# A change to a kernel

A Trainium2 kernel in Tile. Each change is traced through the code before it is run; then its result is given, and at the end why.

## The inputs

From the reference program:

~~~python
D_MODEL = 1024
BATCH = 1
SEQ = 512
DEPTH = 2
EPS = 1e-6
CONV_WIDTH = 3
A_HEADS = 8
A_HEAD_DIM = 64
A_WIDTH = A_HEADS * A_HEAD_DIM
POOL_WINDOWS = (2, 4, 8, 16)
B_GROUPS = len(POOL_WINDOWS)
B_GROUP_DIM = 128
B_WIDTH = B_GROUPS * B_GROUP_DIM
EVEN_IN = 3 * A_WIDTH + B_WIDTH
EVEN_MIX = A_WIDTH + B_WIDTH
CHUNK = 128
C_HEADS = 8
C_HEAD_DIM = 128
C_WIDTH = C_HEADS * C_HEAD_DIM
D_FF = 2816
N_EVEN = (DEPTH + 1) // 2
N_ODD = DEPTH // 2
kernel_name = "hybrid_conv_pool_sgu_trunk"
_drawn_inputs = setup_inputs
def setup_inputs(seed: int = 0) -> dict:
    key = jax.random.key(seed)
    ks = jax.random.split(key, 20)
    f32 = jnp.float32
    nrm = lambda k, shape, s: jax.random.normal(k, shape, f32) * s
    return {
        "x": nrm(ks[0], (BATCH, SEQ, D_MODEL), 1.0),
        "norm_mix": 1.0 + nrm(ks[1], (DEPTH, D_MODEL), 0.05),
        "norm_ffn": 1.0 + nrm(ks[2], (DEPTH, D_MODEL), 0.05),
        "final_norm": 1.0 + nrm(ks[3], (D_MODEL,), 0.05),
        "w_in_even": nrm(ks[4], (N_EVEN, D_MODEL, EVEN_IN), D_MODEL ** -0.5),
        "conv_a": nrm(ks[5], (N_EVEN, CONV_WIDTH, A_WIDTH), CONV_WIDTH ** -0.5),
        "w_pool": nrm(ks[6], (N_EVEN, B_GROUPS, B_GROUP_DIM, B_GROUP_DIM), B_GROUP_DIM ** -0.5),
        "pool_scale": 1.0 + nrm(ks[7], (N_EVEN, B_WIDTH), 0.1),
        "w_out_even": nrm(ks[8], (N_EVEN, EVEN_MIX, D_MODEL), EVEN_MIX ** -0.5),
        "w_in_odd": nrm(ks[9], (N_ODD, D_MODEL, 2 * C_WIDTH), D_MODEL ** -0.5),
        "sgu_norm": 1.0 + nrm(ks[10], (N_ODD, C_WIDTH), 0.05),
        "w_spatial": nrm(ks[11], (N_ODD, C_HEADS, CHUNK, CHUNK), CHUNK ** -0.5),
        "b_spatial": 1.0 + nrm(ks[12], (N_ODD, C_HEADS, CHUNK), 0.05),
        "w_out_odd": nrm(ks[13], (N_ODD, C_WIDTH, D_MODEL), C_WIDTH ** -0.5),
        "w_ffn_gate": nrm(ks[14], (DEPTH, D_MODEL, D_FF), D_MODEL ** -0.5),
        "w_ffn_up": nrm(ks[15], (DEPTH, D_MODEL, D_FF), D_MODEL ** -0.5),
        "conv_ffn": nrm(ks[16], (DEPTH, CONV_WIDTH, D_FF), CONV_WIDTH ** -0.5),
        "b_conv_ffn": nrm(ks[17], (DEPTH, D_FF), 0.02),
        "w_ffn_down": nrm(ks[18], (DEPTH, D_FF, D_MODEL), D_FF ** -0.5),
    }
def setup_inputs(seed=0):
    import zlib
    import numpy as np
    out = dict(_drawn_inputs(seed))
    spreads = {}
    factors = {'sgu_norm': 4.152, 'b_spatial': 2.868, 'b_conv_ffn': 5.152}
    for name, (base, spread) in spreads.items():
        noise = np.random.default_rng([zlib.crc32(name.encode()), seed]).standard_normal(out[name].shape)
        drawn = base * np.exp(spread * noise) if base else spread * noise
        out[name] = __import__('jax').numpy.asarray(drawn.astype(out[name].dtype))
    for name, factor in factors.items():
        out[name] = (out[name] * factor).astype(out[name].dtype)
    return out
~~~

## The kernel

This version passes the check below. Parts that the changes do not touch are left out, as marked.

~~~python
from contextlib import ExitStack
import concourse.bass as bass
import concourse.tile as tile
from concourse import mybir
from concourse._compat import with_exitstack
from concourse.masks import make_identity
F32 = mybir.dt.float32
F32R = mybir.dt.float32r
BF16 = mybir.dt.bfloat16
AF = mybir.ActivationFunctionType
ALU = mybir.AluOpType
PSUM = bass.MemoryType.PSUM
P = 128
D = 1024
S = 512
NK = D // P
NT = S // P
FF = 2816
NF = FF // P
EPS = 1e-6
WINDOWS = (2, 4, 8, 16)
PAD = 16
WARM = 8
LINE = 64
@with_exitstack
def tile_trunk(ctx: ExitStack, tc: tile.TileContext, x, norm_mix, norm_ffn, final_norm,
# ... lines 27 to 32 left out
    cp = ctx.enter_context(tc.tile_pool(name="cp", bufs=1))
    wp = ctx.enter_context(tc.tile_pool(name="wp", bufs=1))
    tp = ctx.enter_context(tc.tile_pool(name="tp", bufs=2))
    ps_mm = ctx.enter_context(tc.tile_pool(name="ps_mm", bufs=7, space=PSUM))
    ps_aux = ctx.enter_context(tc.tile_pool(name="ps_aux", bufs=1, space=PSUM))
    def mm_bank(name):
        return ps_mm.tile([P, 512], F32, tag="mm", name=name)
    def aux_bank(name):
        return ps_aux.tile([P, 512], F32, tag="aux", name=name)
    idle = tp.tile([P, 512], BF16, tag="rstd", name="idle")
# ... lines 43 to 46 left out
    ident = cp.tile([P, P], F32, name="ident")
    make_identity(nc, ident)
    small = cp.tile([P, LINE], F32, name="small")
    ones = small[:, :1]
    nc.gpsimd.memset(ones, 1.0)
    def params0():
        return params("0", [
            ("ca", conv_rows(conv_a[0]), 12), ("psc", rows_of(pool_scale[0]), 4),
            ("ffn", rows_of(norm_ffn[0]), NK), ("cf", conv_rows(conv_ffn[0]), 3 * NF),
            ("bf", rows_of(b_conv_ffn[0]), NF)])
    def params1():
        return params("1", [
            ("mix", rows_of(norm_mix[1]), NK), ("bsp", b_spatial[0], NK),
            ("ffn", rows_of(norm_ffn[1]), NK), ("cf", conv_rows(conv_ffn[1]), 3 * NF),
            ("bf", rows_of(b_conv_ffn[1]), NF)])
    inorder = tc.keep_in_program_order
    def behind(ins, first):
        if first is not None:
            tc.add_manual_dep(ins.ins, first.ins.name, mybir.DependencyInfo(
                mybir.DependencyClass.NoSync, mybir.DependencyReason.DATA), reason="order")
# ... lines 67 to 71 left out
    def params(layer, rows_, queue=nc.sync):
        rows = sum(n for _, _, n in rows_)
        pk = cp.tile([P, P], F32, tag="pk", bufs=1, name=f"pk{layer}")
        at, views = 0, {}
# ... lines 76 to 79 left out
        ps = aux_bank(f"prm_ps{layer}")
        nc.tensor.transpose(ps[:, :rows], pk[:rows, :], ident[:rows, :rows])
        sb = cp.tile([P, P], F32, tag="prm0" if layer == "0" else "prm1", name=f"prm{layer}")
        nc.vector.tensor_copy(sb[:, :rows], ps[:, :rows])
        def col(key, i):
            return sb[:, views[key] + i : views[key] + i + 1]
        return col
    def rows_of(ap):
        return ap.rearrange("(r p) -> r p", p=P)
    def conv_rows(ap):
        return ap.rearrange("w (r p) -> (w r) p", p=P)
    def fetch(src, a, b, name):
        raw = wp.tile([P, a, b], F32, tag="raw", bufs=4, name=f"raw_{name}")
        nc.sync.dma_start(raw, src)
        return raw, a, b, name
    def weights(src, a, b, name):
        return parts(*fetch(src, a, b, name))
    def summed(raw, a, b, name):
        hi = wp.tile([P, a, b], F32R, tag="whi", bufs=6, name=f"whi_{name}")
        lo = wp.tile([P, a, b], F32R, tag="wlo", bufs=6, name=f"wlo_{name}")
        nc.scalar.activation(lo, raw, AF.Copy, scale=-1.0)
        nc.gpsimd.dma_start(lo, raw, accum_op=ALU.add)
        nc.scalar.activation(hi, raw, AF.Copy)
        return hi, lo
    def parts(raw, a, b, name, after=(None, None)):
        hi = wp.tile([P, a, b], F32R, tag="whi", bufs=6, name=f"whi_{name}")
        lo = wp.tile([P, a, b], F32R, tag="wlo", bufs=6, name=f"wlo_{name}")
        behind(nc.scalar.activation(hi, raw, AF.Copy), after[1])
        behind(nc.vector.tensor_tensor(lo, raw, hi.bitcast(F32), ALU.subtract), after[0])
        return hi, lo
    def mm3(ps, lhs, rhs, start, stop):
        nc.tensor.matmul(ps, lhs[0], rhs[0], start=start, stop=False)
        nc.tensor.matmul(ps, lhs[0], rhs[1], start=False, stop=False)
        nc.tensor.matmul(ps, lhs[1], rhs[0], start=False, stop=stop)
    def group(name, outs, ks, lhs, rhs, tail, on_done, before=None, at_end=None):
        banks = {}
        head = max(0, len(ks) - tail)
        order = [(i, j) for i in range(head) for j in outs]
        order += [(i, j) for j in outs for i in range(head, len(ks))]
        at = -1
# ... lines 120 to 132 left out
    h = [cp.tile([P, S], F32, tag=f"h{k}", name=f"h{k}") for k in range(NK)]
    hg = [(cp.tile([P, S], F32R, name=f"hgh{k}"), cp.tile([P, S], F32R, name=f"hgl{k}"))
          for k in range(NK)]
    def hg_k(k):
        return hg[k][0], hg[k][1]
    class Norm:
        def __init__(self, name, gain):
            self.name, self.gain, self.n = name, gain, 0
            self.ssq = tp.tile([P, S], F32, tag="ssq", bufs=1, name=f"ssq_{name}")
        def add(self, k):
            g = self.gain(k)
            nc.scalar.activation(hg[k][0], h[k], AF.Copy, scale=g)
            nc.vector.scalar_tensor_tensor(hg[k][1], h[k], g, hg[k][0].bitcast(F32),
                                           op0=ALU.mult, op1=ALU.subtract)
            self.square(k)
        def square(self, k, order=lambda ins: ins):
            if self.n == 0:
                order(nc.scalar.activation(self.ssq, h[k], AF.Square))
            else:
                sq = tp.tile([P, S], F32, tag="sq", name=f"sq_{self.name}{k}")
                order(nc.scalar.activation(sq, h[k], AF.Square))
                nc.gpsimd.tensor_tensor(self.ssq, self.ssq, sq, ALU.add)
            self.n += 1
        def rstd_spread(self, order=lambda ins: ins):
            ps = aux_bank(f"ssr_{self.name}")
            for t in range(NT):
                order(nc.tensor.transpose(ps[:, t * P : (t + 1) * P],
                                          self.cols[:, t : t + 1].to_broadcast([P, P]), ident))
            r = tp.tile([P, S], F32, tag="rstd", name=f"rstd_{self.name}")
            nc.scalar.copy(r, ps)
            return r
        def rstd_cols(self, order=lambda ins: ins):
            ps = aux_bank(f"ssc_{self.name}")
            for t in range(NT):
                order(nc.tensor.matmul(ps[:, t : t + 1], self.ssq[:, t * P : (t + 1) * P],
                                       ones, start=True, stop=True))
            self.cols = inv_sqrt_cols(ps[:, :NT], NT, f"{self.name}c")
            return self.cols
    def work(key, n, name):
        if n == S:
            return tp.tile([P, S], F32, tag="sq", name=f"{key}_{name}")
        return tp.tile([P, LINE], F32, tag=key, bufs=1, name=f"{key}_{name}")[:, :n]
    def newton(ms, n, name, r):
        sd = work("sd", n, name)
        nc.scalar.activation(sd, ms, AF.Sqrt)
        nc.vector.reciprocal(r, sd)
        nc.vector.tensor_tensor(ms, ms, r, ALU.mult)
        nc.vector.scalar_tensor_tensor(ms, ms, -0.5, r, op0=ALU.mult, op1=ALU.mult)
    def inv_sqrt(r, ss, n, name):
        ms = work("ms", n, name)
        nc.vector.tensor_scalar(ms, ss, 1.0 / D, EPS, op0=ALU.mult, op1=ALU.add)
        newton(ms, n, name, r)
        nc.vector.scalar_tensor_tensor(r, ms, 1.5, r, op0=ALU.add, op1=ALU.mult)
    def inv_sqrt_cols(ss, n, name):
        r = tp.tile([P, LINE], F32, tag="rc", name=f"rc_{name}")[:, :n]
        inv_sqrt(r, ss, n, name)
        return r
    def split(pool, src, name, scale=1.0, tag="a", bufs=None):
        hi = pool.tile([P, S], F32R, tag=f"{tag}hi", bufs=bufs, name=f"{name}_hi")
        lo = pool.tile([P, S], F32R, tag=f"{tag}lo", bufs=bufs, name=f"{name}_lo")
        nc.scalar.activation(hi, src, AF.Copy, scale=scale)
        if isinstance(scale, float):
            nc.vector.tensor_tensor(lo, src, hi.bitcast(F32), ALU.subtract)
        else:
            nc.vector.scalar_tensor_tensor(lo, src, scale, hi.bitcast(F32),
                                           op0=ALU.mult, op1=ALU.subtract)
        return hi, lo
    def conv3(dst, src, w0, w1, w2):
        nc.vector.tensor_scalar_mul(dst, src[:, 0:S], w0)
        nc.vector.scalar_tensor_tensor(dst, src[:, 1 : S + 1], w1, dst, op0=ALU.mult, op1=ALU.add)
        nc.vector.scalar_tensor_tensor(dst, src[:, 2 : S + 2], w2, dst, op0=ALU.mult, op1=ALU.add)
    NPADDED = 3
    ROW = S + PAD
    rows3 = cp.tile([P, NPADDED * ROW + PAD], F32, name="rows3")
# ... lines 207 to 210 left out
    def padded_tile():
        turn[0] += 1
        return padded[turn[0] % NPADDED]
    def project(name, w, acts, ks, norm, before=None):
        for gi in range(2):
            c0 = gi * 512
# ... lines 217 to 223 left out
            def lhs(k, j):
                hi, lo, n = chunks[k]
                cs = slice(j * P, (j + 1) * P)
                return hi[:, n, cs], lo[:, n, cs]
            def done(j, ps):
                k = gi * 4 + j
                nc.vector.tensor_tensor(h[k], ps, h[k], ALU.add)
                if norm is not None:
                    norm.add(k)
            group(f"{name}{gi}", range(4), ks, lhs, lambda k, j: acts[k], 4, done,
                  before if gi == 0 else None)
    prm0 = prm1 = None
    def in_fetch(name, w, c0, k, n):
        return fetch(w[k * P : (k + n) * P, c0 : c0 + 512].rearrange("(k p) c -> p k c", p=P),
                     n, 512, f"{name}_{k}")
    def in_parts(chunks, k, raw, after=(None, None)):
        hi, lo = parts(*raw, after=after)
        for i in range(raw[1]):
            chunks[k + i] = hi[:, i, :], lo[:, i, :]
    def in_group(name, w, c0, lhs_is_weight, on_done, tail, chunks=None, before=None,
                 after=(None, None)):
        if chunks is None:
            chunks = {}
            for k in range(0, NK, 2):
                in_parts(chunks, k, in_fetch(name, w, c0, k, 2), after)
        def wt(k, j):
            cs = slice(j * P, (j + 1) * P)
            return chunks[k][0][:, cs], chunks[k][1][:, cs]
        def wt_wide(k, j):
            return chunks[k]
        def tokens(k, j):
            cs = slice(j * P, (j + 1) * P)
            return hg[k][0][:, cs], hg[k][1][:, cs]
        if lhs_is_weight:
            group(name, range(4), list(range(NK)), wt, lambda k, j: hg_k(k), tail, on_done, before)
        else:
            group(name, range(4), list(range(NK)), tokens, wt_wide, tail, on_done, before)
    def mixer0():
        nonlocal prm0
        w = w_in_even[0]
        with tc.tile_pool(name="m0", bufs=1) as mp:
# ... lines 265 to 268 left out
            def load(k, n):
                t = mp.tile([P, NT, n * P], F32, tag="four", bufs=5, name=f"xt{k}")
                nc.sync.dma_start(
                    t, x[:, k * P : (k + n) * P].rearrange("(t p) d -> p t d", p=P))
                for i in range(n):
                    xt[k + i] = t[:, :, i * P : (i + 1) * P]
                raws[k] = in_fetch("z", w, 1536, k, n)
            raws = {}
            fed = [None, None]
            def put_square(ins):
                fed[1] = inorder(ins)
            for k, n in ((0, 1), (1, 1), (2, 2), (4, 2)):
                load(k, n)
            def turn(k):
# ... lines 283 to 285 left out
                if k in raws:
                    raw, a, b, name = raws.pop(k)
                    hi = wp.tile([P, a, b], F32R, tag="whi", bufs=6, name=f"whi_{name}")
                    lo = wp.tile([P, a, b], F32R, tag="wlo", bufs=6, name=f"wlo_{name}")
# ... lines 290 to 305 left out
            def ahead(k):
                for i in (0, 1) if k == 0 else (k + 1,):
                    if i < NK:
                        turn(i)
            W = S + PAD
# ... lines 311 to 314 left out
            def z_copy(g, ps):
                zs[g] = mp.tile([P, S + LINE], F32, tag="z", bufs=2, name=f"z{g}")[:, :W]
                nc.gpsimd.memset(zs[g][:, :PAD], 0.0)
                nc.scalar.copy(zs[g][:, PAD:], ps)
            def z_done(g, ps):
                if g == 0:
                    norm.rstd_cols()
                elif g == 2:
                    rstd[0] = norm.rstd_spread()
                    z_pool(0)
                    z_pool(1)
                z_copy(g, ps)
                if g > 1:
                    z_pool(g)
            def z_pool(g):
# ... lines 330 to 332 left out
                while step < win:
                    s2 = mp.tile([P, S + LINE], F32, tag="zs", bufs=3, name=f"zs{g}_{step}")[:, :W]
# ... lines 335 to 338 left out
                pl = mp.tile([P, S], F32, tag="pl", bufs=2, name=f"pl{g}")
# ... lines 340 to 347 left out
            wpl = mp.tile([P, 4, P], F32, name="wpl")
            nc.sync.dma_start(wpl, w_pool[0].rearrange("g c d -> c g d"))
            wpl_hi = mp.tile([P, 4, P], F32R, name="wpl_hi")
            wpl_lo = mp.tile([P, 4, P], F32R, name="wpl_lo")
# ... lines 352 to 354 left out
            def c_done(j, ps):
                if j % 2 == 0:
                    ac["pair"] = mp.tile([P, 2, S], F32, tag="four", bufs=5, name=f"ac{j}")
                t = ac["pair"][:, j % 2, :]
                nc.vector.tensor_tensor(t, ps, rstd[0], ALU.mult)
                nc.gpsimd.tensor_tensor(t, t, rstd[0], ALU.mult)
                ac[j] = t
            in_group("ac", w, 512, True, c_done, 4, after=fed)
            cv = {}
            def v_done(j, ps):
                p = padded_tile()
                nc.vector.tensor_tensor(p[:, 2:], ps, ac[j], ALU.mult)
                if j % 2 == 0:
                    cv["pair"] = mp.tile([P, 2, S], F32, tag="four", bufs=5, name=f"cv{j}")
                t = cv["pair"][:, j % 2, :]
                conv3(t, p, *(prm0("ca", 4 * i + j) for i in range(3)))
                nc.gpsimd.tensor_tensor(t, t, rstd[0], ALU.mult)
                cv[j] = t
# ... lines 373 to 377 left out
            def b_done(j, ps):
                nc.vector.tensor_tensor(cv[j], ps, cv[j], ALU.mult)
                mix[j] = split(mp, cv[j], f"ya{j}", tag="mix", bufs=8)
            in_group("ab", w, 0, True, b_done, 4)
            nxt = Norm("f0", lambda k: prm0("ffn", k))
            project("oe", w_out_even[0], mix, [4, 5, 6, 7, 0, 1, 2, 3], nxt)
            return nxt
    PARTS = (((0, 2), 0, 2), ((4,), 2, 6), ((6, 8), 6, 10), ((10, 12), 10, 14),
             ((14, 16), 14, 18), ((18, 20), 18, 22))
    HALF = S // 2
    NP = NK // 2
    PAIRS = [k for i in range(NP) for k in (i, i + NP)]
    def ffn_weights(layer, f, order):
        cs = slice(f * P, (f + 2) * P)
        return {(key, half): fetch(
            (w_ffn_gate if key == "g" else w_ffn_up)[layer][half * 512 : (half + 1) * 512, cs]
            .rearrange("(k p) c -> p k c", p=P), 4, 256, f"{key}{layer}_{f}_{half}")
            for key, half in order}
    class Ffn:
        def __init__(self, layer, prm, norm, ap, sums):
            self.layer, self.prm, self.ap, self.acts = layer, prm, ap, {}
            self.norm, self.sums = norm, sums
            self.t23, self.t41 = {}, {}
            self.added = {"g": None, "u": None}
        def conv(self, t, ft):
            ap, prm, n = self.ap, self.prm, f"{self.layer}_{ft}"
            c = ap.tile([P, S], F32, tag="c", bufs=2, name=f"c{n}")
            nc.scalar.activation(c, t[:, 0:S], AF.Copy, scale=prm("cf", ft))
            for i in (1, 2):
                nc.vector.scalar_tensor_tensor(c, t[:, i : S + i], prm("cf", i * NF + ft), c,
                                               op0=ALU.mult, op1=ALU.add)
            return c
        def silu(self, c, ft):
            s = self.ap.tile([P, S], F32, tag="s", bufs=3, name=f"s{self.layer}_{ft}")
            nc.scalar.activation(s, c, AF.Silu, bias=self.prm("bf", ft))
            return s
        def act(self, ft, s):
            self.acts[ft] = split(self.ap, s, f"a{self.layer}_{ft}", tag="a", bufs=4)
        def pair_weights(self, f, order, by_dma=""):
            ch = {}
            for key, half in order:
                name = f"{key}{self.layer}_{f}_{half}"
                raw = wp.tile([P, 4, 2 * P], F32, tag="raw", bufs=4, name=f"raw_{name}")
                w = (w_ffn_gate if key == "g" else w_ffn_up)[self.layer][:, f * P : (f + 2) * P]
                w = w.rearrange("(h k p) c -> p h k c", h=2, p=P)
                for h_ in range(2):
                    nc.sync.dma_start(raw.rearrange("p (k h) c -> p h k c", h=2)[:, h_],
                                      w[:, h_, 2 * half : 2 * half + 2])
                ch[key, half] = (summed if key in by_dma else parts)(raw, 4, 2 * P, name)
            return ch
        def direct(self, f, normed, sets, ch, before=lambda i, j: None):
            layer = self.layer
            banks = {}
# ... lines 431 to 457 left out
        def normalize(self, kp):
            n, r = f"{self.layer}_{kp}", self.r
            x = self.ap.tile([P, 2, S], F32, tag="sum", bufs=3, name=f"x{n}")
            for i, k in enumerate((kp, kp + NP)):
                nc.vector.scalar_tensor_tensor(x[:, i, :], h[k], self.prm("ffn", k), r,
                                               op0=ALU.mult, op1=ALU.mult)
            def halves(dst, src):
                nc.scalar.activation(dst[0], src, AF.Copy)
                nc.vector.tensor_tensor(dst[1], src, dst[0].bitcast(F32), ALU.subtract)
            halves(hg[kp], x[:, 0, :])
            halves(hg[kp + NP], x[:, 1, :])
            b11, b12 = x[:, 0, :HALF], x[:, 0, HALF:]
            b21, b22 = x[:, 1, :HALF], x[:, 1, HALF:]
            t = self.ap.tile([P, 4, HALF], F32, tag="sum", bufs=3, name=f"t{n}")
            nc.vector.tensor_tensor(t[:, 1, :], b22, b12, ALU.subtract)
            nc.vector.tensor_tensor(t[:, 0, :], t[:, 1, :], b11, ALU.add)
            nc.vector.tensor_tensor(t[:, 3, :], b12, b11, ALU.subtract)
            nc.vector.tensor_tensor(t[:, 2, :], b21, t[:, 0, :], ALU.subtract)
            self.t23[kp] = self.sums(kp)
            t41 = self.ap.tile([P, 2, 2, HALF], F32R, name=f"t41_{n}")
            self.t41[kp] = t41[:, 0], t41[:, 1]
            for (hi, lo), src in ((self.t23[kp], t[:, :2, :]), (self.t41[kp], t[:, 2:, :])):
                if kp < 2:
                    halves((hi, lo), src)
                    continue
                nc.scalar.activation(lo, src, AF.Copy, scale=-1.0)
                nc.gpsimd.dma_start(lo, src, accum_op=ALU.add)
                nc.scalar.activation(hi, src, AF.Copy)
        def moving(self, product, kp):
            if product in (1, 2, 3):
                k = kp if product == 1 else kp + NP
                c = slice(HALF, S) if product == 3 else slice(0, HALF)
                return hg[k][0][:, c], hg[k][1][:, c]
            if product in (6, 7):
                return tuple(t[:, product - 6, :] for t in self.t23[kp])
            return tuple(t[:, {4: 0, 5: 1}[product], :] for t in self.t41[kp])
        BANK = {1: "a", 6: "a", 7: "a", 4: "a", 5: "e", 3: "e", 2: "b"}
        def multiply(self, banks, name, product, weights_):
            at = self.BANK[product]
            first = at not in banks
            if first:
                banks[at] = mm_bank(f"{name}{at}")
            ps = banks[at][:, :HALF]
            hi, lo = weights_
            for kp in range(NP):
                b_hi, b_lo = self.moving(product, kp)
                a_hi, a_lo = hi[:, kp, :], lo[:, kp, :]
                for l, r, end in ((a_hi, b_hi, False), (a_hi, b_lo, False),
                                  (a_lo, b_hi, kp == NP - 1)):
                    nc.tensor.matmul(ps, l, r, start=first, stop=end, skip_group_check=True)
                    first = False
            return ps
        def unit(self, name):
            return [wp.tile([P, 2, 4, P], F32R, tag=f"w{x}", bufs=6, name=f"w{x}_{name}")
                    for x in ("hi", "lo")]
        def halves(self, hi, lo, src):
            nc.scalar.activation(hi, src, AF.Copy)
            nc.vector.tensor_tensor(lo, src, hi.bitcast(F32), ALU.subtract)
        def both(self, f):
            layer, ap, n = self.layer, self.ap, f"{self.layer}_{f}"
            raws = ffn_weights(layer, f, [(key, half) for half in range(2) for key in "gu"])
            stat = {}
            def put(key, product, hi_lo, i):
                stat[key, product] = hi_lo[0][:, i], hi_lo[1][:, i]
            w = self.unit(f"a11_{n}")
# ... lines 523 to 525 left out
            for key in "gu":
                r0, r1 = raws[key, 0][0], raws[key, 1][0]
                s12, s34 = (ap.tile([P, 2, 4, P], F32, tag="sum", bufs=3, name=f"{x}{key}_{n}")
# ... lines 529 to 548 left out
            kept = ap.tile([P, 3, HALF], F32, tag="kept", bufs=1, name=f"kept{n}")
# ... lines 550 to 555 left out
            s, pending = {}, {}
            def after(key, product, ps):
                if (key, product) in dst:
                    nc.scalar.copy(dst[key, product], ps)
# ... lines 560 to 583 left out
            self.act(f, s[0])
        def hidden(self, f, before=lambda i, j: None):
            if f == 0:
                def first(i, j):
                    before(i, j)
                    if (i, j) == (1, 2):
                        self.norm.rstd_cols(inorder)
                    elif (i, j) == (2, 1):
                        self.r = self.norm.rstd_spread(inorder)
# ... lines 593 to 602 left out
    def ffn0(norm):
        nonlocal prm1
        with tc.tile_pool(name="f0", bufs=1) as ap:
            def sums(kp):
                return [ap.tile([P, 2, HALF], F32R, name=f"t23{i}_{kp}") for i in "hl"]
# ... lines 608 to 617 left out
    def mixer1(norm):
        w = w_in_odd[0]
        with tc.tile_pool(name="m1", bufs=1) as mp:
            g_bc = mp.tile([P, 1, D], F32, name="g_bc")
            nc.scalar.dma_start(g_bc, sgu_norm.rearrange("(o l) d -> o l d", o=1)
                                .to_broadcast([P, 1, D]))
            ws = mp.tile([P, NK, P], F32, tag="v", bufs=4, name="ws")
            nc.scalar.dma_start(ws, w_spatial[0].rearrange("h t s -> t h s"))
            nc.gpsimd.affine_select(out=ws, in_=ws, pattern=[[0, NK], [-1, P]],
                                    compare_op=ALU.is_ge, fill=0.0, base=0, channel_multiplier=1)
            wsT_hi = mp.tile([P, NK, P], F32R, name="wsT_hi")
            wsT_lo = mp.tile([P, NK, P], F32R, name="wsT_lo")
            def turn_spatial(k):
                if k not in (3, 4):
                    return
                q = k - 3
                ps = aux_bank(f"wst{q}")
                for i in range(4):
                    inorder(nc.tensor.transpose(ps[:, i * P : (i + 1) * P], ws[:, 4 * q + i, :],
                                                ident))
                hi = wsT_hi[:, 4 * q : 4 * q + 4, :]
                pv = ps.rearrange("p (h t) -> p h t", t=P)
                nc.scalar.activation(hi, pv, AF.Copy)
                nc.vector.tensor_tensor(wsT_lo[:, 4 * q : 4 * q + 4, :], pv, hi.bitcast(F32),
                                        ALU.subtract)
            rcol = []
            def r_of(t):
                if not rcol:
                    rcol.append(norm.rstd_cols())
                return rcol[0][:, t : t + 1]
            v = [mp.tile([P, D], F32, tag="v", bufs=4, name=f"v{t}") for t in range(NT)]
            ssv = mp.tile([P, 4, PAD], F32, name="ssv")[:, :, :NT]
            def v_done(half):
                def done(t, ps):
                    dst = v[t][:, half * 512 : (half + 1) * 512]
                    nc.scalar.activation(dst, ps, AF.Gelu, scale=r_of(t))
                    sq = tp.tile([P, S], F32, tag="sq", name=f"sqv{half}_{t}")
                    nc.scalar.activation(sq, dst, AF.Square, accum_out=ssv[:, half, t : t + 1])
                return done
            in_group("v0", w, 1024, False, v_done(0), 2, before=turn_spatial)
            in_group("v1", w, 1536, False, v_done(1), 4)
            nc.vector.tensor_tensor(ssv[:, 0, :], ssv[:, 0, :], ssv[:, 1, :], ALU.add)
            rv = inv_sqrt_cols(ssv[:, 0, :], NT, "v")
            vn = []
            for half in range(2):
                hi = mp.tile([P, NT, S], F32R, tag="vn", bufs=4, name=f"vnh{half}")
                lo = mp.tile([P, NT, S], F32R, tag="vn", bufs=4, name=f"vnl{half}")
                for t in range(NT):
                    src = v[t][:, half * 512 : (half + 1) * 512]
                    nc.scalar.activation(hi[:, t, :], src, AF.Copy, scale=rv[:, t : t + 1])
                    nc.vector.scalar_tensor_tensor(lo[:, t, :], src, rv[:, t : t + 1],
                                                   hi[:, t, :].bitcast(F32),
                                                   op0=ALU.mult, op1=ALU.subtract)
                vn.append((hi, lo))
            u, gt, mix = {}, {}, {}
            def u_done(half):
                u[half] = mp.tile([P, NT, S], F32, tag="u", bufs=2, name=f"u{half}")
                def done(t, ps):
                    nc.scalar.activation(u[half][:, t, :], ps, AF.Gelu, scale=r_of(t))
                return done
            def by_chunk(ap):
                return ap.rearrange("p (n c) -> p n c", c=P)
            def spatial(j):
                ps = mm_bank(f"sp{j}")
                cs = slice(j % 4 * P, (j % 4 + 1) * P)
                mm3(ps, (wsT_hi[:, j, :], wsT_lo[:, j, :]),
                    (vn[j // 4][0][:, :, cs], vn[j // 4][1][:, :, cs]), True, True)
                if j % 2 == 0:
                    gt["pair"] = mp.tile([P, 2, S], F32, tag="v", bufs=4, name=f"gt{j}")
                g = by_chunk(gt["pair"][:, j % 2, :])
                nc.vector.tensor_tensor(
                    g, by_chunk(ps),
                    g_bc[:, :, j * P : (j + 1) * P].to_broadcast([P, NT, P]), ALU.mult)
                gt[j] = g
            def gated(j):
                nc.vector.scalar_tensor_tensor(
                    gt[j], gt[j], prm1("bsp", j), u[j // 4][:, :, j % 4 * P : (j % 4 + 1) * P],
                    op0=ALU.add, op1=ALU.mult)
            def turned(j):
                half, i = j // 4, j % 4
                if i == 0:
                    mix["t", half] = [mp.tile([P, 4, S], F32R, tag="vn", bufs=4,
                                              name=f"mx{half}_{n}") for n in range(2)]
                ps = mm_bank(f"mT{j}")
                for t in range(NT):
                    nc.tensor.transpose(ps[:, t * P : (t + 1) * P], gt[j][:, t, :], ident)
                hi, lo = (x[:, i, :] for x in mix["t", half])
                nc.scalar.activation(hi, ps, AF.Copy)
                nc.vector.tensor_tensor(lo, ps, hi.bitcast(F32), ALU.subtract)
                mix[j] = hi, lo
            in_group("u0", w, 0, False, u_done(0), 4)
            for j in range(NK):
                spatial(j)
                if j < 4:
                    gated(j)
            def first_half(k):
                if 2 <= k < 6:
                    turned(k - 2)
            in_group("u1", w, 512, False, u_done(1), 4, before=first_half)
            for j in range(4, 8):
                gated(j)
            def second_half(k):
                if 1 <= k < 4:
                    for j in ((4,), (5,), (6, 7))[k - 1]:
                        turned(j)
            nxt = Norm("f1", lambda k: prm1("ffn", k))
            project("oo", w_out_odd[0], mix, list(range(NK)), nxt, before=second_half)
            return nxt
    def ffn1(norm):
        with tc.tile_pool(name="f1", bufs=1) as ap:
            def sums(kp):
                return [cp.tile([P, 2, HALF], F32R, tag=f"h{k}", name=f"t23_{k}")
                        for k in (kp, kp + NP)]
            ffn = Ffn(1, prm1, norm, ap, sums)
            acts = ffn.acts
            y = [ap.tile([P, D], F32, name=f"y{t}") for t in range(NT)]
            ssf = ap.tile([P, NT, PAD], F32, name="ssf")[:, :, :2]
            def turn_residual(t, half):
                ps = mm_bank(f"hT{t}_{half}")
                for i in range(4):
                    nc.tensor.transpose(ps[:, i * P : (i + 1) * P],
                                        h[half * 4 + i][:, t * P : (t + 1) * P], ident)
                nc.scalar.copy(y[t][:, half * 512 : (half + 1) * 512], ps)
            def before(i, j):
                if i < 2:
                    turn_residual(j, i)
            for groups, a, b in PARTS:
# ... lines 745 to 747 left out
                if last:
                    fin = wp.tile([P, D], F32, tag="raw", bufs=4, name="fin")
# ... lines 750 to 757 left out
                def lhs(ft, j):
                    ts_ = slice((j // 2) * P, (j // 2 + 1) * P)
                    return acts[ft][0][:, ts_], acts[ft][1][:, ts_]
                def rhs(ft, j):
                    c = slice((j % 2) * 512, (j % 2 + 1) * 512)
                    return ch[ft][0][:, 0, c], ch[ft][1][:, 0, c]
                yf = {}
                def done(j, ps):
                    t, half = j // 2, j % 2
                    dst = y[t][:, half * 512 : (half + 1) * 512]
                    nc.vector.tensor_tensor(dst, ps, dst, ALU.add)
                    if not last:
                        return
                    sq = tp.tile([P, S], F32, tag="sq", name=f"sqf{j}")
                    ss = ssf[:, t, half : half + 1]
                    nc.scalar.activation(sq, dst, AF.Square, accum_out=ss)
                    yf[half] = ap.tile([P, S], F32, tag="s", bufs=3, name=f"yf{j}")
                    nc.vector.tensor_tensor(yf[half], dst, fin[:, half * 512 : (half + 1) * 512],
                                            ALU.mult)
                    if half == 0:
                        nc.vector.tensor_scalar(ss, ss, 1.0 / D, EPS, op0=ALU.mult, op1=ALU.add)
                        return
                    ms = ssf[:, t, 0:1]
                    nc.vector.scalar_tensor_tensor(ms, ss, 1.0 / D, ms, op0=ALU.mult, op1=ALU.add)
                    r = tp.tile([P, LINE], F32, tag="rc", name=f"rc_fin{t}")[:, :1]
                    sd = work("sd", 1, f"fin{t}")
                    nc.scalar.activation(sd, ms, AF.Sqrt)
                    nc.vector.reciprocal(r, sd)
                    nc.vector.scalar_tensor_tensor(ms, ms, r, r, op0=ALU.mult, op1=ALU.mult)
                    nc.vector.tensor_scalar(ms, ms, -0.5, 1.5, op0=ALU.mult, op1=ALU.add)
                    nc.vector.tensor_tensor(r, r, ms, ALU.mult)
                    lo, hi = (y[t][:, c * 512 : (c + 1) * 512] for c in range(2))
                    nc.vector.tensor_scalar(lo, yf[0], r, None, op0=ALU.mult)
                    nc.scalar.activation(hi, yf[1], AF.Copy, scale=r)
                    nc.sync.dma_start(out[t * P : (t + 1) * P, :512], lo)
                    nc.scalar.dma_start(out[t * P : (t + 1) * P, 512:], hi)
                group8(f"dn{a}", list(range(a, b)), lhs, rhs, 4, done)
    def group8(name, ks, lhs, rhs, tail, on_done):
        banks = {}
        head = max(0, len(ks) - tail)
        order = [(i, j) for i in range(head) for j in range(8)]
        order += [(i, j) for j in range(8) for i in range(head, len(ks))]
        for i, j in order:
            if j not in banks:
                banks[j] = mm_bank(f"{name}_{j}") if j < 7 else aux_bank(f"{name}_{j}")
            mm3(banks[j], lhs(ks[i], j), rhs(ks[i], j), i == 0, i == len(ks) - 1)
            if i == len(ks) - 1:
                on_done(j, banks[j])
# ... lines 806 to 809 left out
_INS = ["x", "norm_mix", "norm_ffn", "final_norm", "w_in_even", "conv_a", "w_pool", "pool_scale",
        "w_out_even", "w_in_odd", "sgu_norm", "w_spatial", "b_spatial", "w_out_odd", "w_ffn_gate",
        "w_ffn_up", "conv_ffn", "b_conv_ffn", "w_ffn_down"]
_OUTS = [((1, 512, 1024), "float32")]
def kernel(**inputs):
# ... lines 815 to 821 left out
    for name in _INS:
        a = _np.ascontiguousarray(inputs[name])
        arrays[f"in_{name}_dram"] = a
        args.append(nc.dram_tensor(f"in_{name}_dram", a.shape, _mybir.dt.from_np(a.dtype),
                                   kind="ExternalInput").ap())
    for i, (shape, dtype) in enumerate(_OUTS):
        dt = _mybir.dt.from_np(_np.dtype(dtype))
        args.append(nc.dram_tensor(f"out_{i}_dram", shape, dt, kind="ExternalOutput").ap())
# ... lines 830 to 834 left out
~~~

## The check

Each version is built for the chip and then run in the instruction-level simulator with its race detector on. The run must end, and the outputs must be finite and agree with the reference within bounds. A version can fail by a data race, a semaphore race, a deadlock, NaN or inf, wrong values, a read of memory that it has not written, or a refusal by the build. The simulator fills memory that was never written with NaN and refuses most reads of bytes that still belong to an earlier tile. Tile gives a tile its slot at its first write; tiles of one tag take their slots in the order in which the code first writes them, while other ready work may be reordered; a deadlock over slots is found when the kernel is built.

## Change 1, to the kernel above

~~~diff
--- before.py
+++ after.py
@@ -387,6 +387,20 @@
     HALF = S // 2
     NP = NK // 2
     PAIRS = [k for i in range(NP) for k in (i, i + NP)]
+    BANK = {1: "a", 6: "a", 7: "a", 4: "a", 5: "e", 3: "e", 2: "b"}
+    def multiply(banks, name, product, left, right):
+        at = BANK[product]
+        first = at not in banks
+        if first:
+            banks[at] = mm_bank(f"{name}{at}")
+        ps = banks[at][:, :HALF]
+        for kp in range(NP):
+            (a_hi, a_lo), (b_hi, b_lo) = left(kp), right(kp)
+            for l, r, end in ((a_hi, b_hi, False), (a_hi, b_lo, False),
+                              (a_lo, b_hi, kp == NP - 1)):
+                nc.tensor.matmul(ps, l, r, start=first, stop=end, skip_group_check=True)
+                first = False
+        return ps
     def ffn_weights(layer, f, order):
         cs = slice(f * P, (f + 2) * P)
         return {(key, half): fetch(
@@ -491,22 +505,10 @@
             if product in (6, 7):
                 return tuple(t[:, product - 6, :] for t in self.t23[kp])
             return tuple(t[:, {4: 0, 5: 1}[product], :] for t in self.t41[kp])
-        BANK = {1: "a", 6: "a", 7: "a", 4: "a", 5: "e", 3: "e", 2: "b"}
         def multiply(self, banks, name, product, weights_):
-            at = self.BANK[product]
-            first = at not in banks
-            if first:
-                banks[at] = mm_bank(f"{name}{at}")
-            ps = banks[at][:, :HALF]
             hi, lo = weights_
-            for kp in range(NP):
-                b_hi, b_lo = self.moving(product, kp)
-                a_hi, a_lo = hi[:, kp, :], lo[:, kp, :]
-                for l, r, end in ((a_hi, b_hi, False), (a_hi, b_lo, False),
-                                  (a_lo, b_hi, kp == NP - 1)):
-                    nc.tensor.matmul(ps, l, r, start=first, stop=end, skip_group_check=True)
-                    first = False
-            return ps
+            return multiply(banks, name, product, lambda kp: (hi[:, kp, :], lo[:, kp, :]),
+                            lambda kp: self.moving(product, kp))
         def unit(self, name):
             return [wp.tile([P, 2, 4, P], F32R, tag=f"w{x}", bufs=6, name=f"w{x}_{name}")
                     for x in ("hi", "lo")]
@@ -621,45 +623,143 @@
             g_bc = mp.tile([P, 1, D], F32, name="g_bc")
             nc.scalar.dma_start(g_bc, sgu_norm.rearrange("(o l) d -> o l d", o=1)
                                 .to_broadcast([P, 1, D]))
-            ws = mp.tile([P, NK, P], F32, tag="v", bufs=4, name="ws")
-            nc.scalar.dma_start(ws, w_spatial[0].rearrange("h t s -> t h s"))
-            nc.gpsimd.affine_select(out=ws, in_=ws, pattern=[[0, NK], [-1, P]],
-                                    compare_op=ALU.is_ge, fill=0.0, base=0, channel_multiplier=1)
-            wsT_hi = mp.tile([P, NK, P], F32R, name="wsT_hi")
-            wsT_lo = mp.tile([P, NK, P], F32R, name="wsT_lo")
-            def turn_spatial(k):
-                if k not in (3, 4):
-                    return
-                q = k - 3
-                ps = aux_bank(f"wst{q}")
-                for i in range(4):
-                    inorder(nc.tensor.transpose(ps[:, i * P : (i + 1) * P], ws[:, 4 * q + i, :],
-                                                ident))
-                hi = wsT_hi[:, 4 * q : 4 * q + 4, :]
-                pv = ps.rearrange("p (h t) -> p h t", t=P)
-                nc.scalar.activation(hi, pv, AF.Copy)
-                nc.vector.tensor_tensor(wsT_lo[:, 4 * q : 4 * q + 4, :], pv, hi.bitcast(F32),
-                                        ALU.subtract)
-            rcol = []
-            def r_of(t):
-                if not rcol:
-                    rcol.append(norm.rstd_cols())
-                return rcol[0][:, t : t + 1]
+            chunks = {}
+            for kp in range(NP):
+                raw = wp.tile([P, 2, 512], F32, tag="raw", bufs=4, name=f"raw_v0_{kp}")
+                nc.sync.dma_start(raw, w[:, 1024:1536].rearrange(
+                    "(h k p) c -> p h k c", h=2, p=P)[:, :, kp])
+                hi, lo = parts(raw, 2, 512, f"v0_{kp}")
+                chunks[kp], chunks[kp + NP] = (hi[:, 0], lo[:, 0]), (hi[:, 1], lo[:, 1])
+            banks = {}
+            r = None
+            head = NK - 2
+            for i, j in ([(i, j) for i in range(head) for j in range(NT)]
+                         + [(i, j) for j in range(NT) for i in range(head, NK)]):
+                if (i, j) == (1, 2):
+                    norm.rstd_cols(inorder)
+                elif (i, j) == (2, 2):
+                    r = norm.rstd_spread(inorder)
+                k, cs = PAIRS[i], slice(j * P, (j + 1) * P)
+                if j not in banks:
+                    banks[j] = mm_bank(f"v0_{j}")
+                mm3(banks[j], (hg[k][0][:, cs], hg[k][1][:, cs]), chunks[k], i == 0, i == NK - 1)
+            work2 = [mp.tile([P, 2, S], F32, tag="v", bufs=4, name=f"nx{i}") for i in range(4)]
+            both = mp.tile([P, 4, S], F32, tag="u", bufs=2, name="nx4")
+            work2 += [both[:, :2], both[:, 2:]] * 2
             v = [mp.tile([P, D], F32, tag="v", bufs=4, name=f"v{t}") for t in range(NT)]
             ssv = mp.tile([P, 4, PAD], F32, name="ssv")[:, :, :NT]
-            def v_done(half):
-                def done(t, ps):
-                    dst = v[t][:, half * 512 : (half + 1) * 512]
-                    nc.scalar.activation(dst, ps, AF.Gelu, scale=r_of(t))
-                    sq = tp.tile([P, S], F32, tag="sq", name=f"sqv{half}_{t}")
-                    nc.scalar.activation(sq, dst, AF.Square, accum_out=ssv[:, half, t : t + 1])
-                return done
-            in_group("v0", w, 1024, False, v_done(0), 2, before=turn_spatial)
-            in_group("v1", w, 1536, False, v_done(1), 4)
+            def v_square(half, t):
+                sq = tp.tile([P, S], F32, tag="sq", name=f"sqv{half}_{t}")
+                nc.scalar.activation(sq, v[t][:, half * 512 : (half + 1) * 512], AF.Square,
+                                     accum_out=ssv[:, half, t : t + 1])
+            sums = [[mp.tile([P, 2, 4, HALF], F32R, name=f"s{q}_{n}", **where)
+                     for n, where in enumerate(at)]
+                    for q, at in enumerate(((dict(tag="vn", bufs=4),) * 2,
+                                            (dict(tag="u", bufs=2), dict(tag="ws", bufs=1))))]
+            def halves(dst, src):
+                nc.scalar.activation(dst[0], src, AF.Copy)
+                nc.vector.tensor_tensor(dst[1], src, dst[0].bitcast(F32), ALU.subtract)
+            def normalize(kp):
+                x, t = work2[2 * kp], work2[2 * kp + 1]
+                for i, k in enumerate((kp, kp + NP)):
+                    nc.vector.scalar_tensor_tensor(x[:, i, :], h[k], prm1("mix", k), r,
+                                                   op0=ALU.mult, op1=ALU.mult)
+                halves(hg[kp], x[:, 0, :])
+                halves(hg[kp + NP], x[:, 1, :])
+                t = t.rearrange("p a (b c) -> p (a b) c", b=2)
+                a11, a21 = x[:, 0, :HALF], x[:, 0, HALF:]
+                a12, a22 = x[:, 1, :HALF], x[:, 1, HALF:]
+                nc.vector.tensor_tensor(t[:, 0, :], a21, a22, ALU.add)
+                nc.vector.tensor_tensor(t[:, 1, :], t[:, 0, :], a11, ALU.subtract)
+                nc.vector.tensor_tensor(t[:, 2, :], a11, a21, ALU.subtract)
+                nc.vector.tensor_tensor(t[:, 3, :], a12, t[:, 1, :], ALU.subtract)
+                hi, lo = (x[:, kp % 2] for x in sums[kp // 2])
+                if kp >= 2:
+                    halves((hi, lo), t)
+                    return
+                nc.scalar.activation(lo, t, AF.Copy, scale=-1.0)
+                nc.gpsimd.dma_start(lo, t, accum_op=ALU.add)
+                nc.scalar.activation(hi, t, AF.Copy)
+            SUM = {5: 0, 6: 1, 7: 2, 3: 3}
+            def tokens(product, i):
+                def at(kp):
+                    if product in SUM:
+                        cs = slice(i * P, (i + 1) * P)
+                        return tuple(x[:, kp % 2, SUM[product], cs] for x in sums[kp // 2])
+                    k = kp if product == 1 else kp + NP
+                    cs = slice((i + 2 * (product == 4)) * P, (i + 2 * (product == 4) + 1) * P)
+                    return hg[k][0][:, cs], hg[k][1][:, cs]
+                return at
+            class InProducts:
+                def __init__(self, name, c0, first=None):
+                    self.name, self.stat, self.first = name, {}, first
+                    self.raw = {}
+                    for i, j in ((0, 0), (1, 0), (0, 1), (1, 1)):
+                        self.raw[i, j] = fetch(
+                            w[i * 512 : (i + 1) * 512, c0 + j * HALF : c0 + (j + 1) * HALF]
+                            .rearrange("(k p) c -> p k c", p=P), 4, HALF, f"{name}_{i}{j}")
+                def plain(self):
+                    self.put(1, parts, (0, 0))
+                    self.put(2, summed, (1, 0))
+                def put(self, product, how, at):
+                    raw, a, b, name = self.raw[at]
+                    self.stat[product] = how(raw, a, b, f"{name}_{product}")
+                def rest(self):
+                    b11, b21, b12, b22 = (self.raw[at][0] for at in
+                                          ((0, 0), (1, 0), (0, 1), (1, 1)))
+                    behind(nc.vector.tensor_tensor(b12, b12, b11, ALU.subtract), self.first)
+                    self.put(5, parts, (0, 1))
+                    nc.vector.tensor_tensor(b12, b22, b12, ALU.subtract)
+                    self.put(6, parts, (0, 1))
+                    nc.vector.tensor_tensor(b11, b12, b11, ALU.subtract)
+                    self.put(7, parts, (0, 0))
+                    nc.vector.tensor_tensor(b21, b21, b12, ALU.subtract)
+                    self.put(4, parts, (1, 0))
+                    self.put(3, parts, (1, 1))
+                def run(self, out_, done):
+                    banks = ({}, {})
+                    e = {}
+                    for i, product in ((0, 1), (1, 1), (0, 2), (1, 2), (0, 6), (1, 6), (0, 5),
+                                       (0, 7), (1, 5), (1, 7), (0, 4), (0, 3), (1, 4), (1, 3)):
+                        hi, lo = self.stat[product]
+                        ps = multiply(banks[i], f"{self.name}_{i}", product, tokens(product, i),
+                                      lambda kp: (hi[:, kp, :], lo[:, kp, :]))
+                        c = {1: (0, 0), 2: (0, 0), 6: (0, 1), 3: (0, 1), 7: (1, 1), 5: (1, 1),
+                             4: (1, 0)}[product]
+                        dst = out_(i + 2 * c[0])[:, c[1] * HALF : (c[1] + 1) * HALF]
+                        if product in (1, 6):
+                            nc.scalar.copy(dst, ps)
+                        elif product == 5:
+                            e[i] = ps
+                        elif product == 7:
+                            nc.scalar.copy(dst, ps)
+                            self.last = nc.vector.tensor_tensor(dst, e[i], dst, ALU.add)
+                            nc.scalar.activation(dst, dst, AF.Gelu)
+                        elif product == 4:
+                            nc.scalar.activation(dst, ps, AF.Gelu)
+                            done(i + 2)
+                        else:
+                            nc.vector.tensor_tensor(dst, ps, dst, ALU.add)
+                        if product == 3:
+                            row = out_(i)
+                            nc.scalar.activation(row, row, AF.Gelu)
+                            done(i)
+            for t in range(NT):
+                nc.scalar.activation(v[t][:, :512], banks[t], AF.Gelu,
+                                     scale=norm.cols[:, t : t + 1])
+                v_square(0, t)
+            v1 = InProducts("v1", 1536)
+            v1.plain()
+            for kp in range(NP):
+                normalize(kp)
+            v1.rest()
+            v1.run(lambda t: v[t][:, 512:], lambda t: v_square(1, t))
+            u0 = InProducts("u0", 0, v1.last)
+            u0.plain()
             nc.vector.tensor_tensor(ssv[:, 0, :], ssv[:, 0, :], ssv[:, 1, :], ALU.add)
             rv = inv_sqrt_cols(ssv[:, 0, :], NT, "v")
             vn = []
-            for half in range(2):
+            def v_normed(half):
                 hi = mp.tile([P, NT, S], F32R, tag="vn", bufs=4, name=f"vnh{half}")
                 lo = mp.tile([P, NT, S], F32R, tag="vn", bufs=4, name=f"vnl{half}")
                 for t in range(NT):
@@ -669,12 +769,8 @@
                                                    hi[:, t, :].bitcast(F32),
                                                    op0=ALU.mult, op1=ALU.subtract)
                 vn.append((hi, lo))
+            v_normed(0)
             u, gt, mix = {}, {}, {}
-            def u_done(half):
-                u[half] = mp.tile([P, NT, S], F32, tag="u", bufs=2, name=f"u{half}")
-                def done(t, ps):
-                    nc.scalar.activation(u[half][:, t, :], ps, AF.Gelu, scale=r_of(t))
-                return done
             def by_chunk(ap):
                 return ap.rearrange("p (n c) -> p n c", c=P)
             def spatial(j):
@@ -705,15 +801,41 @@
                 nc.scalar.activation(hi, ps, AF.Copy)
                 nc.vector.tensor_tensor(lo, ps, hi.bitcast(F32), ALU.subtract)
                 mix[j] = hi, lo
-            in_group("u0", w, 0, False, u_done(0), 4)
-            for j in range(NK):
-                spatial(j)
-                if j < 4:
-                    gated(j)
-            def first_half(k):
-                if 2 <= k < 6:
-                    turned(k - 2)
-            in_group("u1", w, 512, False, u_done(1), 4, before=first_half)
+            u[0] = mp.tile([P, NT, S], F32, tag="u", bufs=2, name="u0")
+            u0.rest()
+            u0.run(lambda t: u[0][:, t, :], lambda t: None)
+            v_normed(1)
+            ws = wp.tile([P, NK, P], F32, tag="raw", bufs=4, name="ws")
+            nc.scalar.dma_start(ws, w_spatial[0].rearrange("h t s -> t h s"))
+            nc.gpsimd.affine_select(out=ws, in_=ws, pattern=[[0, NK], [-1, P]],
+                                    compare_op=ALU.is_ge, fill=0.0, base=0, channel_multiplier=1)
+            wsT = mp.tile([P, 2, NK, P], F32R, tag="ws", bufs=1, name="wsT")
+            wsT_hi, wsT_lo = wsT[:, 0], wsT[:, 1]
+            def turn_spatial(q):
+                ps = aux_bank(f"wst{q}")
+                for i in range(4):
+                    inorder(nc.tensor.transpose(ps[:, i * P : (i + 1) * P], ws[:, 4 * q + i, :],
+                                                ident))
+                hi = wsT_hi[:, 4 * q : 4 * q + 4, :]
+                pv = ps.rearrange("p (h t) -> p h t", t=P)
+                nc.scalar.activation(hi, pv, AF.Copy)
+                nc.vector.tensor_tensor(wsT_lo[:, 4 * q : 4 * q + 4, :], pv, hi.bitcast(F32),
+                                        ALU.subtract)
+            def along(k):
+                if k in (1, 2):
+                    turn_spatial(k - 1)
+                elif k == 4:
+                    for j in range(4):
+                        spatial(j)
+                        gated(j)
+                elif k in (6, 7):
+                    for j in (0, 1) if k == 6 else (2, 3):
+                        turned(j)
+                        spatial(j + 4)
+            def u1_done(t, ps):
+                nc.scalar.activation(u[1][:, t, :], ps, AF.Gelu)
+            u[1] = mp.tile([P, NT, S], F32, tag="u", bufs=2, name="u1")
+            in_group("u1", w, 512, False, u1_done, 4, before=along)
             for j in range(4, 8):
                 gated(j)
             def second_half(k):
~~~

### Trace

1. The diff, hunk by hunk.
- Hunk 1 adds a free `BANK` and `multiply(banks, name, product, left, right)`, using tag "mm" (7 banks) and columns `:HALF`.
- Hunk 2 makes `Ffn.multiply` call it with two lambdas.
- Hunk 3 removes `ws`, `wsT_*`, `r_of`, `v_done`. It adds a hand-written v0 loop (tags "raw", "whi", "wlo", four "mm" banks, "aux"), `nx0..nx3` in tag "v" (bufs 4), `nx4` in "u" (bufs 2), `sums` in "vn", "vn", "u", "ws", then `normalize`, `tokens`, `InProducts`, the Gelu loop into `v[t]`, and `v_normed`.
- Hunk 4 calls `v_normed(0)` and drops `u_done`.
- Hunk 5 runs `u0` by products, calls `v_normed(1)`, moves `ws` to "raw" and `wsT` to "ws", and adds `along` and `u1_done`.

2. Hunks 1 and 2. `left(kp)` returns `hi[:, kp, :], lo[:, kp, :]` and `right(kp)` returns `self.moving(product, kp)`. The triple order, `start=first` and `stop=end` are unchanged, so the FFN issues the same matmuls.

3. Space in "m1", per partition. Before: g_bc 4 KiB, "v" 4×4 = 16, wsT 4+4 = 8, "vn" 4×8 = 32, "u" 2×8 = 16, total 76 KiB plus `ssv`. After: `nx` is 2×512×4 B = 4 KiB, the size of `v[t]`. Each `sums` tile is 2×4×256×4 B = 8 KiB, `nx4` is 8 KiB, `wsT` is 2×8×128×4 B = 8 KiB. The total is 4+16+32+16+8 = 76 KiB again. In `wp` each new raw, hi and lo tile is 4 KiB (2×512, 4×256 or 8×128 words), as `weights` tiles already are.

4. The v0 loop. `PAIRS` = 0,4,1,5,2,6,3,7. For kp=0 the view `(h k p) c -> p h k c` at `[:, :, 0]` gives rows 0–127 and 512–639, so `chunks[0]` and `chunks[4]` match `hg[0]` and `hg[4]`. For kp=3 they are k=3 and k=7. `start` is at i=0 and `stop` at i=7 on each of four banks. `rstd_cols` at (1,2) writes `norm.cols` before `rstd_spread` at (2,2) reads it, and `r` is set before any `normalize`. `hg` is still unnormalised here and the Gelu applies `scale=norm.cols[:, t : t + 1]`, which is right for token-major output.

5. Tag "v", four slots, eight tiles before the `gt` pairs: `nx0..nx3` and `v0..v3`. The `tile()` calls put `nx` first, but a slot is given at the first write. Which tiles does the code write first? After the class definition comes:
`for t in range(NT): nc.scalar.activation(v[t][:, :512], banks[t], AF.Gelu, ...)`.
This precedes `for kp in range(NP): normalize(kp)`. The only writes to `work2` are inside `normalize`. The first-write order is therefore v0, v1, v2, v3, nx0, nx1, nx2, nx3. Trips t=0..3 take slots 1 to 4, and none is left.

6. Can a `v[t]` be released before `nx0` needs a slot? `normalize(0)` has `x = work2[0]` = `nx0`, and its first instruction `scalar_tensor_tensor(x[:, i, :], h[k], ...)` is the fifth first write of the tag. It waits for some `v[t]` to be released, which follows all accesses of that tile. The later accesses of every `v[t]` are:
- the writes to `v[t][:, 512:]` in `v1.run`;
- the reads `src = v[t][:, half * 512 : ...]` in `v_normed(0)` and `v_normed(1)`.

Follow t=0. `dst` for product 6 is `v[0][:, 768:1024]`, copied from bank "a" after the product-6 matmuls. Their left operand for kp=0 is `sums[0][n][:, 0, 1, cs]`, written in `normalize(0)` from `t` = `nx1`, which is computed from `nx0`. For t=1 the same holds with i=1. For t=2 and t=3, products 7 and 4 read `sums[0]` and the rewritten `hg`. Also `rv` needs `v_square(1, t)` for all four t, and `v_normed` needs `rv`.

So `nx0` waits for a release of a `v[t]`, and every such release waits on data made from `nx0`. No reordering of other work breaks this, since same-tag first writes keep code order. The cycle is closed, and a deadlock over slots is found at build time.

7. The other tags, briefly.
- "u": `nx4` and `s1_0` are first written in `normalize(2)`. `nx4` is free after `normalize(3)`, so `u0` fits. `s1_0` is free after `u0.run`, so `u1` fits.
- "vn": `s0_0`, `s0_1`, `vnh0`, `vnl0` fill four slots. `v_normed(1)` comes after `u0.run`, the last reader of `s0_*`. `mx0_*` follow `spatial(0..3)`, the last readers of `vn[0]`.
- "ws": `wsT` is written after `u0.run` has finished with `s1_1`.
- "whi"/"wlo": seven products on six slots. The seventh, product 3, waits for product 1, whose matmuls need only `hg` and `stat[1]`, so that wait ends.
- "mm": `run` opens a, b, e for two values of i, six of seven banks, and the v0 banks are freed by the Gelu loop.

8. The algebra. With tokens as rows, `t` holds S1=A21+A22, S2=S1−A11, S3=A11−A21, S4=A12−S2, and `SUM` maps 5, 6, 7, 3 to them. In `rest`, `b12` becomes T1=B12−B11 (product 5), then T2=B22−T1 (product 6). `b11` becomes T2−B11 = B22−B12 (product 7), and `b21` becomes B21−T2 (product 4, with A22). Each raw is split by `put` before the next in-place write, and Tile orders that on the tile.
- C11 = copy of P1 plus P2 from bank b.
- C12 = copy of P1+P6, plus bank e holding P5+P3.
- C22 = bank a (P1+P6+P7) plus e while it holds only P5; the read precedes product 3 in the listed order.
- C21 = bank a after product 4.
These are the correct four blocks.

9. PSUM flags and operands. Only the first matmul in each bank has `start`, and later products add on the same 256 columns, whose bits matmuls set. The Trainium skill, "PSUM — Partial Sum Buffer", allows a synchronised read in the middle of a group and at most one PSUM tensor input per VectorE instruction; `tensor_tensor(dst, e[i], dst, ...)` has one. The accumulating DMA into float32r `lo` is issued from GpSimd, the queue that the Trainium skill, "DMA: Bandwidth & Descriptors", names for cast and accumulate, and `lo` is written by the preceding Copy.

10. `u1` reads `hg` as rewritten by `normalize`, so a Gelu without scale is right. `gated(0..3)` read `u[0]`, complete after `u0.run`. The point at which `group` calls `along(k)` is left out, so that placement is not judged.

11. Weighing. The indices, the algebra, the space and the other tags close. One fault remains, in tag "v": the four `v[t]` take all slots at the Gelu loop and cannot be released until results derived from `nx0` exist. It holds on every schedule and is met at build time, before any value or race is checked. The forecast is a deadlock.

Verdict before the run: it deadlocks (chance of passing: 6 in 100).

### Result

The version deadlocked.

~~~text
DeadlockException: Deadlock detected!
Tile nx0_4967 (needed by I-5010, InstTensorScalarPtr from kernel.py::665) is waiting for a slot of tag 'v' of pool 'm1' (bufs=4); all of that tag's slots are held by v0_4972, v1_4973, v2_4974, v3_4975.
Tile whi_v1_11_3_5080 (needed by I-5082, InstActivation from kernel.py::107) is waiting for a slot of tag 'whi' of pool 'wp' (bufs=6); all of that tag's slots are held by whi_v1_00_1_5001, whi_v1_00_7_5071, whi_v1_01_5_5061, whi_v1_01_6_5066, whi_v1_10_2_5005, whi_v1_10_4_5076.
Tile raw_u0_11_5290 (needed by I-5291, InstDMACopy from kernel.py::93) is waiting for a slot of tag 'raw' of pool 'wp' (bufs=4); all of that tag's slots are held by raw_u0_00_5284, raw_u0_01_5288, raw_u0_10_5286, raw_v1_11_4999.
If the tiles on a line above must be live at the same time, raise bufs= for their tag or give some of them another tag.
  line 952, in kernel: with _tile.TileContext(nc) as tc:
~~~

## Trying a fix

Steps 5 and 6 found this fault: the message's `nx0_4967` is the fifth first write of tag 'v' (`bufs=4`), behind `v0_4972` to `v3_4975`. The 'whi' and 'raw' lines follow from it. A repair must write `nx0..nx3` first, so the Gelu loop belongs after `normalize`.

~~~diff
--- before.py
+++ after.py
@@ -745,12 +745,12 @@
                             nc.scalar.activation(row, row, AF.Gelu)
                             done(i)
+            v1 = InProducts("v1", 1536)
+            v1.plain()
+            for kp in range(NP):
+                normalize(kp)
             for t in range(NT):
                 nc.scalar.activation(v[t][:, :512], banks[t], AF.Gelu,
                                      scale=norm.cols[:, t : t + 1])
                 v_square(0, t)
-            v1 = InProducts("v1", 1536)
-            v1.plain()
-            for kp in range(NP):
-                normalize(kp)
             v1.rest()
             v1.run(lambda t: v[t][:, 512:], lambda t: v_square(1, t))
~~~

`nx0..nx3` now take the four slots and depend on no `v[t]`; after `normalize(0)` and `normalize(1)` each slot can pass to a `v[t]`. The v0 banks stay held longer, but they and the six of `v1.run` need not be live together, since the Gelu loop waits on no product. `norm.cols` stays live and the space total is unchanged. The remaining risk is a later slot or value fault that the build stop hid, or one in left-out `group` lines. Chance of passing: 86 in 100.

The patched version passed the check.

The pass confirms that the order of first writes in tag "v" was the fault, and that the waits on "whi" and "raw" end with it. The patch cures the cycle and gives up the chance to run the v0 Gelus before `normalize`. The loop could likely also stand between `normalize(1)` and `normalize(2)`, as `nx4` lies in "u". The "must" before the patch is too strong: as the message says, more `bufs` for the tag or another tag for some of the tiles is also a way out, where the space allows it. No hunk was tested alone, and nothing ran on a chip.

## Why change 1 failed

The rule is that of the check: slots go by first write, in code order within a tag, and are freed after a tile's last access. Before the change tag "v" held `ws` ahead of the four `v[t]`, and `turn_spatial` used `ws` without reading any `v[t]`, so its slot always came free. The build stops while the instructions are being ordered, so no program exists and nothing reaches a chip.

The trace in hindsight. Steps 5 and 6 decided it and hold, though step 6's list of later accesses leaves out the reads in `v_square`, which do not open the cycle. Step 7 is false on "whi": "whose matmuls need only `hg` and `stat[1]`, so that wait ends". That `hg` is the one `halves(hg[kp], x[:, 0, :])` rewrites from `nx0`, so the wait does not end in this version. It is a consequence of the "v" cycle and is gone in the patched version. Step 11 repeats the slip with "the other tags close": the message also lists "whi" and "raw" as stuck, and step 7 never counted "raw". The pass, which came from a change of order only, supports steps 3, 4, 8 and 9 in the simulator, and shows that the `along(k)` placement, which step 10 left open for lack of `group`, works there.

To carry over. When a change adds tiles to a tag or moves a first write in it, list the tag's tiles by first write rather than by `tile()` call, and count them against `bufs`. For each tile that finds no slot, check whether every holder's last access waits for that tile's first write, be it through data, through the order of first writes in the tag, through a slot of another tag or through an order that the code adds, as `inorder` and `behind` do.
